# A change to a kernel

A Trainium2 kernel in Tile. Each change is traced through the code before it is run; then its result is given, and at the end why.

## The inputs

From the reference program:

~~~python
D_MODEL = 1024
BATCH = 1
SEQ = 2048
DEPTH = 2
CHUNK = 64
N_META = 16
EPS = 1e-6
N_EVEN = (DEPTH + 1) // 2
N_ODD = DEPTH // 2
CONV_W = 4
LRU_WIDTH = D_MODEL
LRU_BLOCKS = 4
LRU_BLOCK = LRU_WIDTH // LRU_BLOCKS
RG_LRU_C = 8.0
SSD_WIDTH = D_MODEL
SSD_HEAD_DIM = 64
SSD_HEADS = SSD_WIDTH // SSD_HEAD_DIM
SSD_GROUPS = 2
SSD_HPG = SSD_HEADS // SSD_GROUPS
SSD_STATE = 128
SSD_CHUNK = CHUNK
SSD_CONV_DIM = SSD_WIDTH + 2 * SSD_GROUPS * SSD_STATE
EVEN_SPLITS = (LRU_WIDTH, 2 * LRU_WIDTH, 2 * LRU_WIDTH + SSD_WIDTH,
               2 * LRU_WIDTH + SSD_WIDTH + SSD_CONV_DIM)
EVEN_IN = 2 * LRU_WIDTH + SSD_WIDTH + SSD_CONV_DIM + SSD_HEADS
EVEN_MIX = LRU_WIDTH + SSD_WIDTH
SB_HEADS = 16
SB_HEAD_DIM = D_MODEL // SB_HEADS
SB_WIDTH = SB_HEADS * SB_HEAD_DIM
SB_BLOCK = 128
ODD_IN = 4 * SB_WIDTH
kernel_name = 'hybrid_rglru_ssd_stickbreaking_meta'
~~~

The reference program's inputs, by name, type and shape:

~~~text
x: float32 [1, 2048, 1024]
meta: float32 [16, 1024]
even_norm: float32 [1, 1024]
even_w_in: float32 [1, 1024, 4624]
lru_conv_w: float32 [1, 4, 1024]
lru_conv_b: float32 [1, 1024]
lru_w_a: float32 [1, 4, 256, 256]
lru_b_a: float32 [1, 1024]
lru_w_x: float32 [1, 4, 256, 256]
lru_b_x: float32 [1, 1024]
lru_lambda: float32 [1, 1024]
ssd_conv_w: float32 [1, 4, 1536]
ssd_conv_b: float32 [1, 1536]
ssd_dt_bias: float32 [1, 16]
ssd_a_log: float32 [1, 16]
ssd_d: float32 [1, 16]
ssd_norm: float32 [1, 1024]
even_w_out: float32 [1, 2048, 1024]
odd_norm: float32 [1, 1024]
odd_w_in: float32 [1, 1024, 4096]
odd_w_out: float32 [1, 1024, 1024]
final_norm: float32 [1024]
~~~

## The kernel

This version passes the check below. Parts that the changes do not touch are left out, as marked.

~~~python
from contextlib import ExitStack
import concourse.bass as bass
import concourse.tile as tile
from concourse import mybir
from concourse.masks import make_identity
from concourse._compat import with_exitstack
F32 = mybir.dt.float32
F32R = mybir.dt.float32r
F16 = mybir.dt.float16
I32 = mybir.dt.int32
AF = mybir.ActivationFunctionType
ALU = mybir.AluOpType
AX = mybir.AxisListType
PSUM = bass.MemoryType.PSUM
DRAM = bass.MemoryType.DRAM
P = 128
D = 1024
KT = 8
NM = 16
SEQ = 2048
L = NM + SEQ
EPS = 1e-6
HEADS = 16
EXP_MASK = 0x7F800000
TILES = [(0, NM)] + [(NM + P * i, P) for i in range(SEQ // P)]
NT = len(TILES)
# ... lines 27 to 29 left out
def trunk_kernel(ctx: ExitStack, tc: tile.TileContext, a: dict, out: bass.AP, stop=None):
    nc = tc.nc
    V, S, G, T = nc.vector, nc.scalar, nc.gpsimd, nc.tensor
    def pool(name, bufs=1, side="left", space=None, stack=None):
        kw = dict(name=name, bufs=bufs, reuse_waits="tile")
        if space is not None:
            kw["space"] = space
        if side == "right":
            kw["side"] = "right"
        return (stack or ctx).enter_context(tc.tile_pool(**kw))
    dram = pool("dram", space=DRAM)
    const = pool("const")
    slab = pool("slab")
    small = pool("small", bufs=3)
    x, meta = a["x"], a["meta"]
    w_in0 = a["even_w_in"][0]
# ... lines 46 to 48 left out
    ya_d = dram.tile([2, P, KT, L], F16, name="ya_d")
    xbc_d = dram.tile([P, 12, L], F32, name="xbc_d")
    z_d = dram.tile([L, D], F32, name="z_d")
    ac_d = dram.tile([HEADS, NT, P], F32, name="ac_d")
    h1_d = dram.tile([L, D], F32, name="h1_d")
    o_d = dram.tile([P, KT, SEQ], F32, name="o_d")
    ident = const.tile([P, P], F32, name="ident")
    make_identity(nc, ident)
    ones = const.tile([P, P], F32, name="ones")
    V.memset(ones, 1.0)
    tri = const.tile([P, P], F32, name="tri")
    G.affine_select(out=tri, in_=ones, pattern=[[1, P]], compare_op=ALU.is_ge,
                    fill=0.0, base=0, channel_multiplier=-1)
    nhalf = const.tile([P, 1], F32, name="nhalf")
    V.memset(nhalf, -0.5)
    uh = slab.tile([P, KT, L], F16, name="uh")
    ul = slab.tile([P, KT, L], F16, name="ul")
    def rows(t):
        t0, n = TILES[t]
        return meta if t == 0 else x[0, t0 - NM:t0 - NM + n, :]
    def pow2_floor(dst, src):
        V.tensor_scalar(out=dst, in0=src, scalar1=1e-30, scalar2=None, op0=ALU.max)
        V.tensor_scalar(out=dst.bitcast(I32), in0=dst.bitcast(I32), scalar1=EXP_MASK,
                        scalar2=None, op0=ALU.bitwise_and)
    def rstd_of(ss, n, width, k=1.0):
        r = small.tile([P, 1], F32, name="rstd")
        V.tensor_scalar(out=r[:n], in0=ss[:n], scalar1=1.0 / (width * k * k),
                        scalar2=EPS / (k * k), op0=ALU.mult, op1=ALU.add)
        G.tensor_tensor(out=r[:n], in0=r[:n], in1=nhalf[:n], op=ALU.pow)
        return r
    def scaled_gain(p, src, name):
        row = p.tile([P, D], F32, name=name)
        nc.sync.dma_start(out=row, in_=src.rearrange("(o n) -> o n", o=1).to_broadcast([P, D]))
        m = small.tile([P, 1], F32, name="gm")
        V.tensor_reduce(out=m, in_=row, op=ALU.max, axis=AX.X, apply_absolute_value=True)
        p2 = small.tile([P, 1], F32, name="gp")
        pow2_floor(p2, m)
        r = small.tile([P, 1], F32, name="gr")
        V.reciprocal(out=r, in_=p2)
        V.tensor_scalar(out=row, in0=row, scalar1=r, scalar2=512.0, op0=ALU.mult, op1=ALU.mult)
# ... lines 89 to 101 stand in the diff
            self.groups, self.raws, self.ready = groups, {}, {}
        def load(self, i):
            if i >= len(self.groups):
                return
            src = self.groups[i]
            n = src.shape[1]
            raw = self.wp.tile([P, KT, self.width], F32, name="wraw", bufs=2)
            nc.sync.dma_start(out=raw[:, :, :n], in_=src.rearrange("(k p) c -> p k c", p=P))
            self.raws[i] = raw, n
        def scale(self, i):
            if i >= len(self.groups):
                return
            raw, n = self.raws[i]
            m = small.tile([P, 1], F32, name="wm")
            V.tensor_reduce(out=m, in_=raw[:, :, :n], op=ALU.max, axis=AX.XY, apply_absolute_value=True)
            ps = self.ps.tile([P, 1], F32, name="wps", tag="misc")
            T.matmul(ps, ones, m, start=True, stop=True)
            p2 = small.tile([P, 1], F32, name="wp2")
            pow2_floor(p2, ps)
            s = small.tile([P, 1], F32, name="ws")
            V.reciprocal(out=s, in_=p2)
            V.tensor_scalar(out=s, in0=s, scalar1=16384.0, scalar2=None, op0=ALU.mult)
            c = small.tile([P, 1], F32, name="wc", bufs=4)
            V.tensor_scalar(out=c, in0=p2, scalar1=self.inv_u, scalar2=1.0 / 16384.0,
                            op0=ALU.mult, op1=ALU.mult)
            self.ready[i] = s, c
        def split(self, i):
            if i >= len(self.groups):
                return
            raw, n = self.raws.pop(i)
            s, c = self.ready[i]
            hi = self.wp.tile([P, KT, self.width], F16, name="whi", bufs=2)
            lo = self.wp.tile([P, KT, self.width], F16, name="wlo", bufs=2)
            S.activation(out=hi[:, :, :n], in_=raw[:, :, :n], func=AF.Copy, scale=s)
            V.scalar_tensor_tensor(out=lo[:, :, :n], in0=raw[:, :, :n], scalar=s, in1=hi[:, :, :n],
                                   op0=ALU.mult, op1=ALU.subtract)
            self.ready[i] = hi, lo, c
        def take(self, i):
            return self.ready.pop(i)
    def mm3(ps, lhs, rhs, nk, start=True, stop=True):
        lh, ll = lhs
        rh, rl = rhs
        for k in range(nk):
            T.matmul(ps, lh(k), rh(k), start=start and k == 0, stop=False)
            T.matmul(ps, lh(k), rl(k), start=False, stop=False)
            T.matmul(ps, ll(k), rh(k), start=False, stop=stop and k == nk - 1)
    def softplus(p, xin, dst, n, rows_=P):
        shape = list(xin.shape)
        t = [p.tile([P] + shape[1:], F32, name=f"sp{n}{i}") for i in range(3)]
        e, s2, q = [v[:rows_] for v in t]
        V.scalar_tensor_tensor(out=e, in0=xin, scalar=-1.0, in1=xin, op0=ALU.mult, op1=ALU.max)
        S.activation(out=e, in_=e, func=AF.Exp, scale=-1.0)
        V.tensor_scalar(out=q, in0=e, scalar1=2.0, scalar2=None, op0=ALU.add)
        V.reciprocal(out=q, in_=q)
        V.tensor_tensor(out=e, in0=e, in1=q, op=ALU.mult)
        V.tensor_tensor(out=s2, in0=e, in1=e, op=ALU.mult)
        V.tensor_scalar(out=q, in0=s2, scalar1=1.0 / 17, scalar2=None, op0=ALU.mult)
        for d in (15, 13, 11, 9, 7, 5, 3):
            V.scalar_tensor_tensor(out=q, in0=q, scalar=1.0 / d, in1=s2, op0=ALU.add, op1=ALU.mult)
        V.scalar_tensor_tensor(out=q, in0=q, scalar=1.0, in1=e, op0=ALU.add, op1=ALU.mult)
        V.tensor_scalar(out=e, in0=xin, scalar1=0.0, scalar2=None, op0=ALU.max)
        V.scalar_tensor_tensor(out=dst, in0=q, scalar=2.0, in1=e, op0=ALU.mult, op1=ALU.add)
    prm = const.tile([P, KT, 9], F32, name="prm")
    scv = const.tile([P, 12, 5], F32, name="scv")
# ... lines 166 to 197 stand in the diff
            if src is not None:
                nc.sync.dma_start(out=pr[i:i + src.shape[0]], in_=src)
# ... lines 200 to 210 stand in the diff
        nl = p01.tile([P, KT], F32, name="nl")
        V.tensor_scalar(out=nl, in0=prm[:, :, 7], scalar1=-1.0, scalar2=None, op0=ALU.mult)
# ... lines 213 to 235 stand in the diff
            (lambda k: hi[:, k, h * P:(h + 1) * P], lambda k: lo[:, k, h * P:(h + 1) * P]),
            (lambda k: uh[:, k, c0:c0 + n], lambda k: ul[:, k, c0:c0 + n]), KT)
        return ps
    def conv_block(p, ps, c0, n, cvec, wv, bv, wlast, xprev, dst, defer):
        xin = p.tile([P, 3 + CW], F32, name="xin", bufs=3)
        S.activation(out=xin[:, 3:3 + n], in_=ps[:, :n], func=AF.Copy, scale=cvec)
        if xprev is None:
            V.memset(xin[:, 0:3], 0.0)
        else:
            px, pn = xprev
            V.tensor_copy(out=xin[:, 0:3], in_=px[:, pn:pn + 3])
        S.activation(out=dst[:, c0:c0 + n], in_=ps[:, :n], func=AF.Identity, scale=wlast, bias=bv)
        for j in range(3):
# ... lines 249 to 309 stand in the diff
            hi, lo, c = ready.pop(gi)
            lx = []
            for h in range(2):
                kt = 2 * j + h
                wl = small.tile([P, 1], F32, name="wl")
                V.tensor_scalar(out=wl, in0=prm[:, kt, 3:4], scalar1=c, scalar2=None, op0=ALU.mult)
                lxt = lr.tile([P, L], F32, name="lx", bufs=2)
                lx.append(lxt)
                xp = None
                for ci, (c0, n) in enumerate(CHUNKS):
                    ps = feature_chunk(hi, lo, h, c0, n)
                    xp = conv_block(lr, ps, c0, n, c, prm[:, kt, 0:3], prm[:, kt, 4:5], wl, xp, lxt, None)
                    if h == 0 and ci == 2:
                        prep_scale(gi + 1)
                        prep_split(gi + 1)
                        prep_load(gi + 2)
# ... lines 326 to 328 left out
            gi += 1
            hi, lo, c = ready.pop(gi)
            gw = []
            for nm in ("lru_w_a", "lru_w_x"):
                graw = lr.tile([P, 2, 256], F32, name="graw", bufs=1)
                nc.sync.dma_start(out=graw, in_=a[nm][0, j].rearrange("(k p) c -> p k c", p=P))
                gh = lr.tile([P, 2, 256], F32R, name="gh", bufs=2)
                gl = lr.tile([P, 2, 256], F32R, name="gl", bufs=2)
                S.activation(out=gh, in_=graw, func=AF.Copy)
                V.tensor_tensor(out=gl, in0=graw, in1=gh.bitcast(F32), op=ALU.subtract)
                gw.append((gh, gl))
            R = [lr.tile([P, L], F32, name="R", bufs=2) for _ in range(2)]
            I = [lr.tile([P, L], F32, name="I", bufs=2) for _ in range(2)]
            H = [lr.tile([P, L], F32, name="H", bufs=2) for _ in range(2)]
            for ci, (c0, n) in enumerate(CHUNKS):
                xh = lr.tile([P, 2, CW], F32R, name="xh", bufs=2)
                xl = lr.tile([P, 2, CW], F32R, name="xl", bufs=2)
                for h in range(2):
                    S.activation(out=xh[:, h, :n], in_=lx[h][:, c0:c0 + n], func=AF.Copy)
                    V.tensor_tensor(out=xl[:, h, :n], in0=lx[h][:, c0:c0 + n],
                                    in1=xh[:, h, :n].bitcast(F32), op=ALU.subtract)
                for h in range(2):
                    kt = 2 * j + h
                    for w, dst, bi in ((gw[0], R, 5), (gw[1], I, 6)):
                        ps = psA.tile([P, CW], F32, name="acc", bufs=5)
                        mm3(ps[:, :n],
                            (lambda k: w[0][:, k, h * P:(h + 1) * P], lambda k: w[1][:, k, h * P:(h + 1) * P]),
                            (lambda k: xh[:, k, :n], lambda k: xl[:, k, :n]), 2)
                        S.activation(out=dst[h][:, c0:c0 + n], in_=ps[:, :n], func=AF.Sigmoid,
                                     bias=prm[:, kt, bi:bi + 1])
                    V.tensor_tensor(out=I[h][:, c0:c0 + n], in0=I[h][:, c0:c0 + n],
                                    in1=lx[h][:, c0:c0 + n], op=ALU.mult)
            def chain(h, kt, R, I, H):
                q = lr.tile([P, L // 2], F32, name="q", bufs=1)
                yield
                S.activation(out=H[h], in_=R[h], func=AF.Tanh, scale=psp[:, kt:kt + 1])
                S.activation(out=R[h], in_=R[h], func=AF.Exp, scale=nsp[:, kt:kt + 1])
                yield
                for s in range(2):
                    sl_ = slice(s * L // 2, (s + 1) * L // 2)
                    S.activation(out=q, in_=R[h][:, sl_], func=AF.Square)
                    V.scalar_tensor_tensor(out=H[h][:, sl_], in0=q, scalar=1.0, in1=H[h][:, sl_],
                                           op0=ALU.add, op1=ALU.mult)
                    yield
                S.activation(out=H[h], in_=H[h], func=AF.Sqrt)
# ... lines 374 to 376 left out
                V.tensor_tensor_scan(out=H[h], data0=R[h], data1=I[h], initial=0.0,
                                     op0=ALU.mult, op1=ALU.add)
# ... lines 379 to 382 left out
            for h in range(2):
                kt = 2 * j + h
                for ci, (c0, n) in enumerate(CHUNKS):
                    ps = feature_chunk(hi, lo, h, c0, n)
                    sg = lr.tile([P, CW], F32, name="sg", bufs=2)
                    S.activation(out=sg[:, :n], in_=ps[:, :n], func=AF.Silu, scale=c)
                    V.tensor_tensor(out=H[h][:, c0:c0 + n], in0=H[h][:, c0:c0 + n], in1=sg[:, :n], op=ALU.mult)
                    if h == 0 and ci == 2:
                        prep_scale(gi + 1)
                        prep_split(gi + 1)
                        prep_load(gi + 2)
                m = small.tile([P, 1], F32, name="ym")
                V.tensor_reduce(out=m, in_=H[h], op=ALU.max, axis=AX.X, apply_absolute_value=True)
                p2 = small.tile([P, 1], F32, name="yp")
                pow2_floor(p2, m)
                s = small.tile([P, 1], F32, name="ysx")
                V.reciprocal(out=s, in_=p2)
                V.tensor_scalar(out=s, in0=s, scalar1=16384.0, scalar2=None, op0=ALU.mult)
                V.tensor_scalar(out=ysc[:, kt:kt + 1], in0=p2, scalar1=1.0 / 16384.0, scalar2=None, op0=ALU.mult)
                y16 = I[h].bitcast(F16)
                yh, yl = y16[:, 0:L], y16[:, L:2 * L]
                S.activation(out=yh, in_=H[h], func=AF.Copy, scale=s)
                V.scalar_tensor_tensor(out=yl, in0=H[h], scalar=s, in1=yh, op0=ALU.mult, op1=ALU.subtract)
                G.dma_start(out=ya_d[0, :, kt, :], in_=yh)
                G.dma_start(out=ya_d[1, :, kt, :], in_=yl)
# ... lines 408 to 413 stand in the diff
        for j in range(6):
            hi, lo, c = ready.pop(gi)
            for h in range(2):
                b = 2 * j + h
                wl = small.tile([P, 1], F32, name="wl")
                V.tensor_scalar(out=wl, in0=scv[:, b, 3:4], scalar1=c, scalar2=None, op0=ALU.mult)
                cv = xb.tile([P, L], F32, name="cv", bufs=2)
                xp = None
                for ci, (c0, n) in enumerate(CHUNKS):
                    ps = feature_chunk(hi, lo, h, c0, n)
                    xp = conv_block(xb, ps, c0, n, c, scv[:, b, 0:3], scv[:, b, 4:5], wl, xp, cv, None)
                    if h == 0 and ci == 2:
                        prep_scale(gi + 1)
                        prep_split(gi + 1)
                        prep_load(gi + 2)
                S.activation(out=cv, in_=cv, func=AF.Silu)
                G.dma_start(out=xbc_d[:, b, :], in_=cv)
            gi += 1
        woh = wo.tile([P, 16, D], F16, name="woh")
        wol = wo.tile([P, 16, D], F16, name="wol")
        wmx = small.tile([P, 16], F32, name="wmx")
        def wo_pass1(k):
            wr = xb.tile([P, D], F32, name="wr", bufs=3)
# ... lines 437 to 439 left out
        wst = const.tile([P, 16], F32, name="wst")
        woc = const.tile([P, 1], F32, name="woc")
        def wo_scale():
            m = small.tile([P, 1], F32, name="wm")
            V.tensor_reduce(out=m, in_=wmx, op=ALU.max, axis=AX.X)
            ps = psA.tile([P, 1], F32, name="wps", tag="misc")
            T.matmul(ps, ones, m, start=True, stop=True)
            p2 = small.tile([P, 1], F32, name="wp2")
            pow2_floor(p2, ps)
            s = small.tile([P, 1], F32, name="ws")
# ... lines 450 to 452 left out
        def wo_pass2(k):
            wr = xb.tile([P, D], F32, name="wr", bufs=3)
            nc.sync.dma_start(out=wr, in_=w_out0[k * P:(k + 1) * P, :])
            S.activation(out=woh[:, k, :], in_=wr, func=AF.Copy, scale=wst[:, k:k + 1])
            V.scalar_tensor_tensor(out=wol[:, k, :], in0=wr, scalar=wst[:, k:k + 1], in1=woh[:, k, :],
                                   op0=ALU.mult, op1=ALU.subtract)
        bg.extend([lambda k=k: wo_pass1(k) for k in range(16)])
        bg.append(wo_scale)
        bg.extend([lambda k=k: wo_pass2(k) for k in range(16)])
        for j in range(4):
            hi, lo, c = ready.pop(gi)
            for t in range(NT):
                t0, n = TILES[t]
                ps = psA.tile([P, CW], F32, name="acc", bufs=5)
                mm3(ps[:n, :256],
                    (lambda k: uh[:, k, t0:t0 + n], lambda k: ul[:, k, t0:t0 + n]),
                    (lambda k: hi[:, k, :], lambda k: lo[:, k, :]), KT)
                zt = xb.tile([P, 256], F32, name="zt", bufs=3)
                S.activation(out=zt[:n], in_=ps[:n, :256], func=AF.Silu, scale=c[:n])
                G.dma_start(out=z_d[t0:t0 + n, 256 * j:256 * j + 256], in_=zt[:n])
                if t == 8:
                    prep_scale(gi + 1)
                    prep_split(gi + 1)
                    prep_load(gi + 2)
                step(1)
            gi += 1
        while bg:
            step()
    sA.close()
    with ExitStack() as sb:
        pb = pool("pb", bufs=2, stack=sb)
        pb1 = pool("pb1", bufs=1, stack=sb)
        qb = pool("qb", bufs=1, space=PSUM, stack=sb)
        g1row, inv1 = scaled_gain(pb1, a["odd_norm"][0], "g1")
        stt = []
        for g in range(2):
# ... lines 489 to 495 stand in the diff
            return ap.rearrange("p (h d) -> p h d", d=64)
        B = {}
        def loads_a(t):
            t0, n = TILES[t]
            b = B[t] = {}
# ... lines 501 to 510 stand in the diff
            b = B[t]
            b["sz"] = pb.tile([P, D], F32, name="sz", bufs=1)
            nc.sync.dma_start(out=b["sz"][:n], in_=z_d[t0:t0 + n, :])
        def load_y(t):
            t0, n = TILES[t]
            b = B[t]
            b["ya"] = pb.tile([P, 2, KT, P], F16, name="ya", bufs=1)
            nc.sync.dma_start(out=b["ya"][:, 0, :, :n], in_=ya_d[0, :, :, t0:t0 + n])
            nc.sync.dma_start(out=b["ya"][:, 1, :, :n], in_=ya_d[1, :, :, t0:t0 + n])
        def load_h(t):
            t0, n = TILES[t]
            b = B[t]
            b["h"] = pb.tile([P, D], F32, name="h", bufs=1)
            nc.sync.dma_start(out=b["h"][:n], in_=rows(t))
        def s1(t):
            t0, n = TILES[t]
            b = B[t]
            xs = b["xs"]
            gps = qb.tile([P, 2, P], F32, name="gps", tag="gb")
            for g in range(2):
                T.matmul(gps[:n, g, :n], xs[:, 8 + g, :n], xs[:, 10 + g, :n], start=True, stop=True)
            gm = pb1.tile([P, 2, P], F32, name="gmk")
            V.tensor_tensor(out=gm[:n, :, :n], in0=gps[:n, :, :n],
                            in1=tri[:n, :n].unsqueeze(1).to_broadcast([n, 2, n]), op=ALU.mult)
            bps = qb.tile([P, 2, P], F32, name="bps", tag="gb")
            for g in range(2):
                T.transpose(bps[:n, g, :], xs[:, 8 + g, :n], ident)
            bt = b["bt"] = pb1.tile([P, 2, P], F32, name="bt")
            S.activation(out=bt[:n], in_=bps[:n], func=AF.Copy)
            X = b["X"] = pb1.tile([P, D], F32, name="X")
            for k0 in (0, 4):
                xps = qb.tile([P, 512], F32, name="tr", bufs=2)
                for k in range(4):
                    T.transpose(xps[:n, k * P:(k + 1) * P], xs[:, k0 + k, :n], ident)
                S.activation(out=X[:n, k0 * P:k0 * P + 512], in_=xps[:n], func=AF.Copy)
            xd = b["xd"] = pb1.tile([P, D], F32, name="xd")
            xe = b["xe"] = pb1.tile([P, D], F32, name="xe")
# ... lines 548 to 562 stand in the diff
            b = B[t]
            gs = slice(512 * g, 512 * g + 512)
            hs = slice(8 * g, 8 * g + 8)
            st = stt[g]
            yo = qb.tile([P, 512], F32, name="sac", bufs=3)
# ... lines 568 to 574 stand in the diff
            y = b["y"][:n, gs]
            G.tensor_tensor(out=v3(st), in0=v3(st), in1=bc(ela[:, t, hs], P, 8), op=ALU.mult)
            V.tensor_tensor(out=v3(y), in0=v3(yo[:n]), in1=bc(eac[:, t, hs], n, 8), op=ALU.mult)
            V.tensor_tensor(out=y, in0=y, in1=yd[:n], op=ALU.add)
            V.tensor_tensor(out=st, in0=st, in1=dsp, op=ALU.add)
# ... lines 580 to 594 stand in the diff
            if part == 0:
                b["ops"] = [qb.tile([P, 512], F32, name="ops%d" % h) for h in range(2)]
            y = b["ya"] if part == 0 else b["yb"]
            for h in range(2):
                hs = slice(512 * h, 512 * h + 512)
                mm3(b["ops"][h][:n],
                    (lambda k: y[:, 0, k, :n], lambda k: y[:, 1, k, :n]),
                    (lambda k: woh[:, 8 * part + k, hs], lambda k: wol[:, 8 * part + k, hs]),
                    KT, start=part == 0, stop=part == 1)
        def o_done(t):
            t0, n = TILES[t]
            b = B[t]
            h1 = b["h"]
            for h in range(2):
                hs = slice(512 * h, 512 * h + 512)
# ... lines 610 to 628 stand in the diff
                loads_a(t + 1)
            if 0 <= t - 1 < NT:
                o_part(t - 1, 0)
# ... lines 632 to 639 stand in the diff
            if t < NT:
                s2(t, 1)
                if t + 1 < NT:
                    load_z(t + 1)
            if 0 <= t - 1 < NT:
                o_done(t - 1)
            if t < NT:
                s3(t)
    sB.close()
    if stop == "B":
        for nm, t in (("ya", ya_d), ("xbc", xbc_d), ("z", z_d), ("h1", h1_d), ("ac", ac_d)):
            if "dbg_" + nm in a:
                nc.sync.dma_start(out=a["dbg_" + nm], in_=t)
        nc.sync.dma_start(out=a["dbg_uh"], in_=uh)
        nc.sync.dma_start(out=a["dbg_ul"], in_=ul)
        return
    with ExitStack() as sc:
        wp1 = pool("wp1", stack=sc)
        pc = pool("pc", stack=sc)
        qc = pool("qc", space=PSUM, stack=sc)
        onehot = pc.tile([P, 528], F32, name="onehot")
        V.memset(onehot[:, 0:400], 0.0)
        V.tensor_copy(out=onehot[:, 400:528], in_=ident)
# ... lines 663 to 665 left out
            def tile(self, shape, dt, name=None, tag=None):
                return qc.tile(shape, dt, name=name, tag="acc")
        groups = []
        for p in range(8):
            for i in (1, 2, 0, 3):
                groups.append(w_in1[:, D * i + P * p:D * i + P * p + P])
        prep = WPrep(wp1, PSWrap(), inv1, P, groups)
# ... lines 673 to 675 left out
        def split_ps(ps, shape, hname, lname, bufs=2):
            h = pc.tile([P] + shape, F16, name=hname, bufs=bufs)
            l = pc.tile([P] + shape, F16, name=lname, bufs=bufs)
            S.activation(out=h, in_=ps, func=AF.Copy, scale=DN)
            V.scalar_tensor_tensor(out=l, in0=ps, scalar=DN, in1=h, op0=ALU.mult, op1=ALU.subtract)
            return h, l
        def proj(p):
            yield lambda: p < 2 or done[p - 2] == 4
            d = pairs[p] = {"q": {}, "g": {}}
            gi = 4 * p
            if p == 0:
                prep.load(0)
                prep.load(1)
                prep.scale(0)
                prep.split(0)
            def ahead(i, stage):
                if stage == 0:
                    prep.load(i + 1)
                elif stage == 1:
                    prep.scale(i)
                else:
                    prep.split(i)
            d["k"] = kk = pc.tile([P, 2, L], F16, name="kk", bufs=2)
            def fchunk(hi, lo, c0, n, res):
                ps = qc.tile([P, 512], F32, name="acc")
                res.append(ps)
                for k0 in range(0, KT, 2):
                    mm3(ps[:, :n], (lambda k: hi[:, k0 + k, :], lambda k: lo[:, k0 + k, :]),
                        (lambda k: uh[:, k0 + k, c0:c0 + n], lambda k: ul[:, k0 + k, c0:c0 + n]), 2,
                        start=k0 == 0, stop=k0 == KT - 2)
                    yield
            hi, lo, ck = prep.take(gi)
            for ci, (c0, n) in enumerate(CHUNKS):
                res = []
                yield from fchunk(hi, lo, c0, n, res)
# ... lines 711 to 715 left out
                if ci < 3:
                    ahead(gi + 1, ci)
                yield
            hi, lo, cv = prep.take(gi + 1)
            d["v"] = vv = pc.tile([P, 2, NT, P], F16, name="vv", bufs=2)
# ... lines 721 to 723 left out
            for gix, tg in enumerate(([0], [1, 2, 3, 4], [5, 6, 7, 8], [9, 10, 11, 12], [13, 14, 15, 16])):
                ps = qc.tile([P, 4, P], F32, name="acc")
                for ti, t in enumerate(tg):
                    t0, n = TILES[t]
                    mm3(ps[:n, ti, :],
                        (lambda k: uh[:, k, t0:t0 + n], lambda k: ul[:, k, t0:t0 + n]),
                        (lambda k: hi[:, k, :], lambda k: lo[:, k, :]), KT)
                    yield
                vh, vl = vv[:n, 0, tg[0]:tg[-1] + 1, :], vv[:n, 1, tg[0]:tg[-1] + 1, :]
                S.activation(out=vh, in_=ps[:n, :len(tg), :], func=AF.Copy, scale=DN)
                V.scalar_tensor_tensor(out=vl, in0=ps[:n, :len(tg), :], scalar=DN, in1=vh,
                                       op0=ALU.mult, op1=ALU.subtract)
                if gix < 3:
                    ahead(gi + 2, gix)
                yield
            hi, lo, cq = prep.take(gi + 2)
# ... lines 740 to 744 left out
            for ci in range(4):
                c0 = NM + 512 * ci
                yield lambda: done[p - 1] >= ci
                res = []
                yield from fchunk(hi, lo, c0, 512, res)
                h = pc.tile([P, 512], F16, name="sth", bufs=2)
                qt = pc.tile([P, 3, 512], F16, name="qt", bufs=5)
                S.activation(out=h, in_=res[0], func=AF.Copy, scale=DN)
# ... lines 753 to 762 left out
            hi, lo, cg = prep.take(gi + 3)
# ... lines 764 to 775 left out
        def attn(p):
# ... lines 777 to 783 left out
            def zstep(u, hd, j, store):
                i, k0, w, diag = u
# ... lines 786 to 822 left out
            def tstep(u, sub, store):
                i, k0, w, diag = u
                off, kn, vt, jmin = sub
                r = []
                for hd in range(2):
                    tp = qc.tile([P, 512], F32, name="tp", bufs=2)
                    for j in range(jmin, 4):
                        T.transpose(tp[:kn, P * j:P * j + P], store[hd, j][:, off:off + kn], ident)
                    hi = pc.tile([P, 512], F16, name="hi", bufs=4)
                    lo = pc.tile([P, 512], F16, name="lo", bufs=4)
# ... lines 833 to 846 left out
            def subs_of(u):
                i, k0, w, diag = u
# ... lines 849 to 859 left out
            for ui, u in enumerate(units):
                i, k0, w, diag = u
# ... lines 862 to 913 left out
    with ExitStack() as se:
# ... lines 915 to 926 left out
        def d_load(t):
            ot = pe.tile([P, KT, P], F32, name="ot")
            nc.sync.dma_start(out=ot, in_=o_d[:, :, P * t:P * t + P])
            h1 = pe.tile([P, D], F32, name="hd")
# ... lines 931 to 937 left out
        for t in range(SEQ // P):
            h1, oh, ol = nxt
# ... lines 940 to 951 left out
            jk = pe.tile([P, D], F16, name="jke")
            ss = small.tile([P, 1], F32, name="sse")
# ... lines 954 to 980 left out
~~~

## The check

Each version is built for the chip and then run in the instruction-level simulator with its race detector on. The run must end, and the outputs must be finite and agree with the reference within bounds. A version can fail by a data race, a semaphore race, a deadlock, NaN or inf, wrong values, a read of memory that it has not written, or a refusal by the build. The simulator fills memory that was never written with NaN and refuses most reads of bytes that still belong to an earlier tile. Tile gives a tile its slot at its first write; tiles of one tag take their slots in the order in which the code first writes them, while other ready work may be reordered; a deadlock over slots is found when the kernel is built.

## Change 1, to the kernel above

~~~diff
--- before.py
+++ after.py
@@ -89,13 +89,6 @@
         inv = const.tile([P, 1], F32, name=name + "_inv")
         V.tensor_scalar(out=inv, in0=p2, scalar1=1.0 / 512.0, scalar2=None, op0=ALU.mult)
         return row, inv
-    def split_transposed(src, n, hi, lo, k0, c0, ps_pool, tag="tr"):
-        tr = ps_pool.tile([P, 4, P], F32, name=tag, bufs=2)
-        for k in range(4):
-            T.transpose(tr[:, k, :n], src[:n, k * P:(k + 1) * P], ident[:n, :n])
-        S.activation(out=hi[:, k0:k0 + 4, c0:c0 + n], in_=tr[:, :, :n], func=AF.Copy)
-        V.tensor_tensor(out=lo[:, k0:k0 + 4, c0:c0 + n], in0=tr[:, :, :n],
-                        in1=hi[:, k0:k0 + 4, c0:c0 + n], op=ALU.subtract)
     class WPrep:
         def __init__(self, wp, ps_pool, inv_u, width, groups):
             self.wp, self.ps, self.inv_u, self.width = wp, ps_pool, inv_u, width
@@ -166,32 +159,50 @@
     nsp = const.tile([P, KT], F32, name="nsp")
     psp = const.tile([P, KT], F32, name="psp")
     ysc = const.tile([P, 2 * KT], F32, name="ysc")
-    da = const.tile([P, NT, HEADS], F32, name="da")
-    dtt = const.tile([P, NT, HEADS], F32, name="dtt")
-    act = const.tile([P, NT, HEADS], F32, name="act")
-    eac = const.tile([P, NT, HEADS], F32, name="eac")
-    ela = const.tile([P, NT, HEADS], F32, name="ela")
-    dst_ = const.tile([P, NT, HEADS], F32, name="dst_")
-    dsk = const.tile([P, HEADS], F32, name="dsk")
+    def norm_transpose(p, src, n, t0, grow):
+        ss = small.tile([P, 1], F32, name="ss")
+        sh = p.tile([P, D], F16, name="sh")
+        S.activation(out=sh[:n], in_=src[:n], func=AF.Square, accum_out=ss[:n])
+        r = rstd_of(ss, n, D)
+        V.scalar_tensor_tensor(out=src[:n], in0=src[:n], scalar=r[:n], in1=grow[:n],
+                               op0=ALU.mult, op1=ALU.mult)
+        split_dma(p, sh, src, n, uh[:, :, t0:t0 + n], ul[:, :, t0:t0 + n])
+    def split_dma(p, sh, src, n, hi, lo):
+        sl = p.tile([P, D], F16, name="sl")
+        S.activation(out=sh[:n], in_=src[:n], func=AF.Copy)
+        V.tensor_tensor(out=sl[:n], in0=src[:n], in1=sh[:n], op=ALU.subtract)
+        nc.sync.dma_start_transpose(out=hi, in_=sh[:n])
+        nc.sync.dma_start_transpose(out=lo, in_=sl[:n])
+    groups = []
+    for j in range(4):
+        groups.append(w_in0[:, 256 * j:256 * j + 256])
+        groups.append(w_in0[:, 1024 + 256 * j:1280 + 256 * j])
+    groups.append(w_in0[:, 4608:4624])
+    for j in range(6):
+        groups.append(w_in0[:, 3072 + 256 * j:3328 + 256 * j])
+    for j in range(4):
+        groups.append(w_in0[:, 2048 + 256 * j:2304 + 256 * j])
     sA = ctx.enter_context(ExitStack())
     wp = pool("wp", stack=sA)
+    psA = pool("psA", bufs=1, space=PSUM, stack=sA)
     with ExitStack() as s0:
         p0 = pool("p0", bufs=3, side="right", stack=s0)
         p01 = pool("p01", bufs=1, side="right", stack=s0)
-        q0 = pool("q0", bufs=2, space=PSUM, stack=s0)
         g0row, inv0 = scaled_gain(p01, a["even_norm"][0], "g0")
+        prep = WPrep(wp, psA, inv0, 256, groups)
+        prep_load, prep_scale, prep_split = prep.load, prep.scale, prep.split
+        ready = prep.ready
         for t in range(NT):
             t0, n = TILES[t]
-            xt = p0.tile([P, D], F32, name="xt")
+            xt = p0.tile([P, D], F32, name="xt", bufs=4)
             nc.sync.dma_start(out=xt[:n], in_=rows(t))
-            jk = p0.tile([P, D], F32, name="jk", bufs=2)
-            ss = small.tile([P, 1], F32, name="ss")
-            S.activation(out=jk[:n], in_=xt[:n], func=AF.Square, accum_out=ss[:n])
-            r = rstd_of(ss, n, D)
-            V.scalar_tensor_tensor(out=xt[:n], in0=xt[:n], scalar=r[:n], in1=g0row[:n],
-                                   op0=ALU.mult, op1=ALU.mult)
-            for k0 in (0, 4):
-                split_transposed(xt[:, k0 * P:(k0 + 4) * P], n, uh, ul, k0, t0, q0, tag="tr")
+            if t == 1:
+                prep_load(0)
+            if t == 3:
+                prep_scale(0)
+                prep_split(0)
+            norm_transpose(p0, xt, n, t0, g0row)
+        prep_load(1)
         pr = p01.tile([9, D], F32, name="pr")
         for i, src in enumerate((a["lru_conv_w"][0], None, None, None, a["lru_conv_b"], a["lru_b_a"],
                                  a["lru_b_x"], a["lru_lambda"], a["ssd_norm"])):
@@ -200,11 +211,11 @@
         pq = p01.tile([5, 1536], F32, name="pq")
         nc.sync.dma_start(out=pq[0:4], in_=a["ssd_conv_w"][0])
         nc.sync.dma_start(out=pq[4:5], in_=a["ssd_conv_b"])
-        tp = q0.tile([P, KT, 9], F32, name="tp", tag="prm", bufs=1)
+        tp = psA.tile([P, KT, 9], F32, name="tp", tag="misc")
         for k in range(KT):
             T.transpose(tp[:, k, :], pr[:, k * P:(k + 1) * P], ident[:9, :9])
         V.tensor_copy(out=prm, in_=tp)
-        tq = q0.tile([P, 12, 5], F32, name="tq", tag="prm", bufs=1)
+        tq = psA.tile([P, 12, 5], F32, name="tq", tag="misc")
         for k in range(12):
             T.transpose(tq[:, k, :], pq[:, k * P:(k + 1) * P], ident[:5, :5])
         V.tensor_copy(out=scv, in_=tq)
@@ -213,23 +224,11 @@
         softplus(p01, nl, psp, "a")
         V.tensor_scalar(out=nsp, in0=psp, scalar1=-8.0, scalar2=None, op0=ALU.mult)
         V.tensor_scalar(out=psp, in0=psp, scalar1=8.0, scalar2=None, op0=ALU.mult)
-    psA = pool("psA", bufs=1, space=PSUM, stack=sA)
     bg = []
     def step(n=1):
         for _ in range(n):
             if bg:
                 bg.pop(0)()
-    groups = [w_in0[:, 4608:4624]]
-    for j in range(4):
-        groups.append(w_in0[:, 256 * j:256 * j + 256])
-        groups.append(w_in0[:, 1024 + 256 * j:1280 + 256 * j])
-    for j in range(6):
-        groups.append(w_in0[:, 3072 + 256 * j:3328 + 256 * j])
-    for j in range(4):
-        groups.append(w_in0[:, 2048 + 256 * j:2304 + 256 * j])
-    prep = WPrep(wp, psA, inv0, 256, groups)
-    prep_load, prep_scale, prep_split = prep.load, prep.scale, prep.split
-    ready = prep.ready
     def feature_chunk(hi, lo, h, c0, n):
         ps = psA.tile([P, CW], F32, name="acc", bufs=5)
         mm3(ps[:, :n],
@@ -249,61 +248,7 @@
             V.scalar_tensor_tensor(out=dst[:, c0:c0 + n], in0=xin[:, j:j + n], scalar=wv[:, j:j + 1],
                                    in1=dst[:, c0:c0 + n], op0=ALU.mult, op1=ALU.add)
         return xin, n
-    prep_load(0)
-    prep_load(1)
-    prep_scale(0)
-    prep_split(0)
-    prep_scale(1)
-    prep_split(1)
-    prep_load(2)
-    hi, lo, c = ready.pop(0)
-    dps = psA.tile([P, NT, HEADS], F32, name="dps", tag="misc")
-    for t in range(NT):
-        t0, n = TILES[t]
-        mm3(dps[:n, t, :],
-            (lambda k: uh[:, k, t0:t0 + n], lambda k: ul[:, k, t0:t0 + n]),
-            (lambda k: hi[:, k, :HEADS], lambda k: lo[:, k, :HEADS]), KT)
-    with ExitStack() as sd:
-        pd = pool("pd", side="right", stack=sd)
-        db = pd.tile([P, HEADS], F32, name="db")
-        al = pd.tile([P, HEADS], F32, name="al")
-        for dst, nm in ((db, "ssd_dt_bias"), (al, "ssd_a_log"), (dsk, "ssd_d")):
-            nc.sync.dma_start(out=dst, in_=a[nm].to_broadcast([P, HEADS]))
-        S.activation(out=al, in_=al, func=AF.Exp)
-        V.tensor_scalar(out=al, in0=al, scalar1=-1.0, scalar2=None, op0=ALU.mult)
-        V.memset(dtt[:, 0, :], 0.0)
-        V.memset(da[:, 0, :], 0.0)
-        for r0, ts_ in ((NM, slice(0, 1)), (P, slice(1, NT))):
-            nn = ts_.stop - ts_.start
-            xx = pd.tile([P, nn, HEADS], F32, name="xx%d" % nn)[:r0]
-            V.scalar_tensor_tensor(out=xx, in0=dps[:r0, ts_, :], scalar=c[:r0],
-                                   in1=db[:r0].unsqueeze(1).to_broadcast([r0, nn, HEADS]),
-                                   op0=ALU.mult, op1=ALU.add)
-            softplus(pd, xx, dtt[:r0, ts_, :], "b%d" % nn, r0)
-            V.tensor_tensor(out=da[:r0, ts_, :], in0=dtt[:r0, ts_, :],
-                            in1=al[:r0].unsqueeze(1).to_broadcast([r0, nn, HEADS]), op=ALU.mult)
-        daf = da.rearrange("p t h -> p (t h)")
-        cps = psA.tile([P, NT * HEADS], F32, name="cps", tag="misc")
-        T.matmul(cps, tri, daf, start=True, stop=True)
-        lps = psA.tile([P, NT * HEADS], F32, name="lps", tag="misc")
-        T.matmul(lps, ones, daf, start=True, stop=True)
-        actf = act.rearrange("p t h -> p (t h)")
-        V.tensor_copy(out=actf, in_=cps)
-        S.activation(out=eac.rearrange("p t h -> p (t h)"), in_=actf, func=AF.Exp)
-        S.activation(out=ela.rearrange("p t h -> p (t h)"), in_=lps, func=AF.Exp)
-        dsf = dst_.rearrange("p t h -> p (t h)")
-        V.tensor_tensor(out=dsf, in0=lps, in1=actf, op=ALU.subtract)
-        S.activation(out=dsf, in_=dsf, func=AF.Exp)
-        V.tensor_tensor(out=dsf, in0=dsf, in1=dtt.rearrange("p t h -> p (t h)"), op=ALU.mult)
-        for q in range(0, NT, 4):
-            m = min(4, NT - q)
-            aps = psA.tile([HEADS, 4, P], F32, name="aps", tag="misc")
-            for i in range(m):
-                T.matmul(aps[:, i, :], da[:, q + i, :], tri, start=True, stop=True)
-            asb = pd.tile([HEADS, 4, P], F32, name="asb")
-            S.activation(out=asb[:, :m, :], in_=aps[:, :m, :], func=AF.Copy)
-            G.dma_start(out=ac_d[:, q:q + m, :], in_=asb[:, :m, :])
-    gi = 1
+    gi = 0
     with ExitStack() as sl:
         lr = pool("lr", bufs=1, side="right", stack=sl)
         for j in range(4):
@@ -408,6 +353,65 @@
             gi += 1
     V.tensor_scalar(out=ysc[:, KT:], in0=prm[:, :, 8], scalar1=1.0 / 1024.0, scalar2=None, op0=ALU.mult)
     sB = ctx.enter_context(ExitStack())
+    dtp = pool("dtp", side="right", stack=sB)
+    da = dtp.tile([P, NT, HEADS], F32, name="da")
+    dtt = dtp.tile([P, NT, HEADS], F32, name="dtt")
+    act = dtp.tile([P, NT, HEADS], F32, name="act")
+    eac = dtp.tile([P, NT, HEADS], F32, name="eac")
+    ela = dtp.tile([P, NT, HEADS], F32, name="ela")
+    dst_ = dtp.tile([P, NT, HEADS], F32, name="dst_")
+    dsk = dtp.tile([P, HEADS], F32, name="dsk")
+    hi, lo, c = ready.pop(gi)
+    prep_scale(gi + 1)
+    prep_split(gi + 1)
+    prep_load(gi + 2)
+    gi += 1
+    dps = psA.tile([P, NT, HEADS], F32, name="dps", tag="misc")
+    for t in range(NT):
+        t0, n = TILES[t]
+        mm3(dps[:n, t, :],
+            (lambda k: uh[:, k, t0:t0 + n], lambda k: ul[:, k, t0:t0 + n]),
+            (lambda k: hi[:, k, :HEADS], lambda k: lo[:, k, :HEADS]), KT)
+    with ExitStack() as sd:
+        pd = pool("pd", side="right", stack=sd)
+        db = pd.tile([P, HEADS], F32, name="db")
+        al = pd.tile([P, HEADS], F32, name="al")
+        for dst, nm in ((db, "ssd_dt_bias"), (al, "ssd_a_log"), (dsk, "ssd_d")):
+            nc.sync.dma_start(out=dst, in_=a[nm].to_broadcast([P, HEADS]))
+        S.activation(out=al, in_=al, func=AF.Exp)
+        V.tensor_scalar(out=al, in0=al, scalar1=-1.0, scalar2=None, op0=ALU.mult)
+        V.memset(dtt[:, 0, :], 0.0)
+        V.memset(da[:, 0, :], 0.0)
+        for r0, ts_ in ((NM, slice(0, 1)), (P, slice(1, NT))):
+            nn = ts_.stop - ts_.start
+            xx = pd.tile([P, nn, HEADS], F32, name="xx%d" % nn)[:r0]
+            V.scalar_tensor_tensor(out=xx, in0=dps[:r0, ts_, :], scalar=c[:r0],
+                                   in1=db[:r0].unsqueeze(1).to_broadcast([r0, nn, HEADS]),
+                                   op0=ALU.mult, op1=ALU.add)
+            softplus(pd, xx, dtt[:r0, ts_, :], "b%d" % nn, r0)
+            V.tensor_tensor(out=da[:r0, ts_, :], in0=dtt[:r0, ts_, :],
+                            in1=al[:r0].unsqueeze(1).to_broadcast([r0, nn, HEADS]), op=ALU.mult)
+        daf = da.rearrange("p t h -> p (t h)")
+        cps = psA.tile([P, NT * HEADS], F32, name="cps", tag="misc")
+        T.matmul(cps, tri, daf, start=True, stop=True)
+        lps = psA.tile([P, NT * HEADS], F32, name="lps", tag="misc")
+        T.matmul(lps, ones, daf, start=True, stop=True)
+        actf = act.rearrange("p t h -> p (t h)")
+        V.tensor_copy(out=actf, in_=cps)
+        S.activation(out=eac.rearrange("p t h -> p (t h)"), in_=actf, func=AF.Exp)
+        S.activation(out=ela.rearrange("p t h -> p (t h)"), in_=lps, func=AF.Exp)
+        dsf = dst_.rearrange("p t h -> p (t h)")
+        V.tensor_tensor(out=dsf, in0=lps, in1=actf, op=ALU.subtract)
+        S.activation(out=dsf, in_=dsf, func=AF.Exp)
+        V.tensor_tensor(out=dsf, in0=dsf, in1=dtt.rearrange("p t h -> p (t h)"), op=ALU.mult)
+        for q in range(0, NT, 4):
+            m = min(4, NT - q)
+            aps = psA.tile([HEADS, 4, P], F32, name="aps", tag="misc")
+            for i in range(m):
+                T.matmul(aps[:, i, :], da[:, q + i, :], tri, start=True, stop=True)
+            asb = pd.tile([HEADS, 4, P], F32, name="asb")
+            S.activation(out=asb[:, :m, :], in_=aps[:, :m, :], func=AF.Copy)
+            G.dma_start(out=ac_d[:, q:q + m, :], in_=asb[:, :m, :])
     wo = pool("wo", side="right", stack=sB)
     with ExitStack() as sx:
         xb = pool("xb", bufs=1, stack=sx)
@@ -489,7 +493,6 @@
             st = pb1.tile([P, 512], F32, name="st%d" % g)
             V.memset(st, 0.0)
             stt.append(st)
-        jk = pb1.tile([P, D], F16, name="jkb")
         def bc(ap, n, m):
             return ap[:n].unsqueeze(2).to_broadcast([n, m, 64])
         def v3(ap):
@@ -501,10 +504,10 @@
             b["xs"] = pb.tile([P, 12, P], F32, name="xs", bufs=2)
             nc.sync.dma_start(out=b["xs"][:, :, :n], in_=xbc_d[:, :, t0:t0 + n])
             b["acr"] = []
-            for g in range(2):
-                acr = pb.tile([P, 8, P], F32, name="acr", bufs=3)
+            for g in range(4):
+                acr = pb.tile([P, 4, P], F32, name="acr", bufs=5)
                 nc.sync.dma_start(out=acr[:n, :, :n],
-                                  in_=ac_d[8 * g:8 * g + 8, t, :n].unsqueeze(0).to_broadcast([n, 8, n]))
+                                  in_=ac_d[4 * g:4 * g + 4, t, :n].unsqueeze(0).to_broadcast([n, 4, n]))
                 b["acr"].append(acr)
         def load_z(t):
             t0, n = TILES[t]
@@ -548,15 +551,15 @@
             G.tensor_tensor(out=v3(xd[:n]), in0=v3(X[:n]), in1=bc(dtt[:, t, :], n, HEADS), op=ALU.mult)
             G.tensor_tensor(out=v3(xe[:n]), in0=v3(X[:n]), in1=bc(dst_[:, t, :], n, HEADS), op=ALU.mult)
             G.tensor_tensor(out=v3(X[:n]), in0=v3(X[:n]), in1=bc(dsk, n, HEADS), op=ALU.mult)
-            for g in range(2):
+            for g in range(4):
                 acr = b["acr"][g]
-                for e in range(8):
-                    hh = 8 * g + e
+                for e in range(4):
+                    hh = 4 * g + e
                     V.tensor_scalar(out=acr[:n, e, :n], in0=acr[:n, e, :n], scalar1=act[:n, t, hh:hh + 1],
                                     scalar2=0.0, op0=ALU.subtract, op1=ALU.min)
                 S.activation(out=acr[:n, :, :n], in_=acr[:n, :, :n], func=AF.Exp)
                 V.tensor_tensor(out=acr[:n, :, :n], in0=acr[:n, :, :n],
-                                in1=gm[:n, g, :n].unsqueeze(1).to_broadcast([n, 8, n]), op=ALU.mult)
+                                in1=gm[:n, g // 2, :n].unsqueeze(1).to_broadcast([n, 4, n]), op=ALU.mult)
             b["y"] = pb1.tile([P, D], F32, name="y")
         def s2(t, g):
             t0, n = TILES[t]
@@ -568,7 +571,7 @@
             T.matmul(yo[:n], b["xs"][:, 10 + g, :n], st, start=True, stop=True)
             yd = qb.tile([P, 512], F32, name="sac", bufs=3)
             for e in range(8):
-                T.matmul(yd[:n, 64 * e:64 * e + 64], b["acr"][g][:n, e, :n],
+                T.matmul(yd[:n, 64 * e:64 * e + 64], b["acr"][2 * g + e // 4][:n, e % 4, :n],
                          b["xd"][:n, 512 * g + 64 * e:512 * g + 64 * e + 64], start=True, stop=True)
             dsp = qb.tile([P, 512], F32, name="sac", bufs=3)
             T.matmul(dsp, b["bt"][:n, g, :], b["xe"][:n, gs], start=True, stop=True)
@@ -580,15 +583,16 @@
             V.tensor_tensor(out=y, in0=y, in1=b["X"][:n, gs], op=ALU.add)
             V.tensor_tensor(out=y, in0=y, in1=b["sz"][:n, gs], op=ALU.mult)
             ss = small.tile([P, 1], F32, name="ssb")
-            S.activation(out=jk[:n, gs], in_=y, func=AF.Square, accum_out=ss[:n])
+            if g == 0:
+                b["sh"] = pb1.tile([P, D], F16, name="sh")
+            S.activation(out=b["sh"][:n, gs], in_=y, func=AF.Square, accum_out=ss[:n])
             r = rstd_of(ss, n, 512, 1024.0)
             S.activation(out=y, in_=y, func=AF.Copy, scale=r[:n])
         def s3(t):
             t0, n = TILES[t]
             b = B[t]
             b["yb"] = pb1.tile([P, 2, KT, P], F16, name="yb")
-            for k0 in (0, 4):
-                split_transposed(b["y"][:, k0 * P:k0 * P + 512], n, b["yb"][:, 0], b["yb"][:, 1], k0, 0, qb)
+            split_dma(pb1, b["sh"], b["y"], n, b["yb"][:, 0, :, :n], b["yb"][:, 1, :, :n])
         def o_part(t, part):
             t0, n = TILES[t]
             b = B[t]
@@ -610,19 +614,11 @@
                 V.scalar_tensor_tensor(out=h1[:n, hs], in0=b["ops"][h][:n], scalar=woc[:n], in1=h1[:n, hs],
                                        op0=ALU.mult, op1=ALU.add)
             nc.sync.dma_start(out=h1_d[t0:t0 + n, :], in_=h1[:n])
-            ss = small.tile([P, 1], F32, name="ssu")
-            S.activation(out=jk[:n], in_=h1[:n], func=AF.Square, accum_out=ss[:n])
-            r = rstd_of(ss, n, D)
-            V.scalar_tensor_tensor(out=h1[:n], in0=h1[:n], scalar=r[:n], in1=g1row[:n],
-                                   op0=ALU.mult, op1=ALU.mult)
-        def u_part(t):
-            t0, n = TILES[t]
-            for k0 in (0, 4):
-                split_transposed(B[t]["h"][:, k0 * P:k0 * P + 512], n, uh, ul, k0, t0, qb)
+            norm_transpose(pb1, h1, n, t0, g1row)
             del B[t]
         loads_a(0)
         load_z(0)
-        for t in range(NT + 2):
+        for t in range(NT + 1):
             if t < NT:
                 s1(t)
             if t + 1 < NT:
@@ -632,8 +628,6 @@
             if t < NT:
                 load_y(t)
                 s2(t, 0)
-            if 0 <= t - 2:
-                u_part(t - 2)
             if 0 <= t - 1 < NT:
                 load_h(t - 1)
                 o_part(t - 1, 1)
~~~

### Trace

1. The hunks in order:
- `split_transposed` goes, a TensorE transpose through PSUM tag `tr`.
- The seven dt tiles leave `const`. `norm_transpose` and `split_dma` arrive, with tags `sh` and `sl` in a passed pool and two DMA transposes. `groups` is built early with the 16-column group at index 8. `psA` opens before `p0` and `q0` goes. `xt` gets 4 slots and the prep of group 0 is interleaved.
- `tp` and `tq` move to `psA` tag `misc`.
- The old `groups` and `prep` code is removed.
- The dt block leaves the front and `gi` starts at 0.
- The dt block returns after the LRU loop, with pool `dtp` on the right side.
- `jkb` goes.
- `acr` becomes four tiles of `[P, 4, P]` with `bufs=5`, followed by `s1`'s loop, `s2`'s index, `b["sh"]` in `pb1`, and `s3` through `split_dma`.
- `o_done` calls `norm_transpose(pb1, ...)`. `u_part` goes, and the loop has NT + 1 = 18 trips.

2. Group order. Is each group ready when popped? Before the LRU loop: `prep_load(0)` at t=1, scale and split at t=3, then `prep_load(1)`. Trip gi=0 pops 0 and at `ci == 2` runs scale(1), split(1), load(2). gi=1 pops 1 and prepares 2. At gi=7 the calls are scale(8), split(8), load(9). The dt block pops 8, splits 9, loads 10 and moves to gi=9. Six conv groups are 9..14 and four z groups 15..18, 19 in all, matching `groups`. Group 8 is `w_in0[:, 4608:4624]`, n=16, and the read is `hi[:, k, :HEADS]`. Every pop finds a triple.

3. Weight slots. `whi` has two: split(9) takes the slot of group 7, whose matmuls all precede it, while group 8 keeps the other. `wraw` has two: load(10) takes the slot of group 8, split at gi=7. Neither wait points forward.

4. PSUM in phase A. `acc` is 5 banks and `misc` 1. `dps` is 17 * 16 * 4 = 1088 bytes and `tp` 288. wps(9) is written and read before `dps`; both `xx` reads of `dps` precede `cps`. `lps` is read by Exp and by the subtraction before `aps`. No holder of `misc` needs a later one.

5. Pool nesting. `p0` and `p01` close before `lr` opens on the right, and `lr` closes before `dtp`. `pd` stands above `dtp` and closes before `wo`. On the left, `xb` closes before `sA.close()`. Of the moved names, `dtt`, `act`, `eac`, `ela`, `dst_`, `dsk` are written in the dt block before `s1` and `s2` read them, and `dtp` lives until `sB.close()`. The order is last in, first out.

6. DMA transposes, legality. They are issued from `nc.sync`, which is HWDGE, write SBUF and carry F16. The Trainium skill's DMA page asks for a partition dimension that is a multiple of 16 and 32-byte alignment: n is 16 or 128, t0 is 0 or 16 + 128i, so starts are multiples of 32 bytes. The same page warns that transposes from different streams corrupt each other; all printed ones are on SP. No rule there is broken.

7. Front phase, slots of `sh` and `sl`. In `p0` both have three slots. Each call writes `sh` (Square), overwrites it by Copy, writes `sl`, then sends both. One call finishes with its pair before the next call's code, so three slots cycle without a circle. The Square output is scratch; the sum goes to fp32 `ss`.

8. `acr`. Trip t holds four tiles and `loads_a(t + 1)` asks for four more out of five. The first takes the spare; the others await `s2(t, 0)` and `s2(t, 1)`, which read `b["acr"][2 * g + e // 4]`. Those need `sz(t)`, loaded in the preceding trip, and nothing of acr(t+1). Head 8g+e maps to tile 2g+e//4, lane e%4, equal to `hh = 4 * g + e`; `gm[:n, g // 2]` gives the group. Bytes fall from 3 * 4096 to 5 * 2048.

9. Phase B, `sh` and `sl` in `pb1`, whose `bufs=1`. Can the two users of these tags overlap? `s2(t, 0)` allocates `b["sh"] = pb1.tile([P, D], F16, name="sh")`, written by Square. Its last readers are in `s3(t)`: `split_dma(pb1, b["sh"], ...)`. Between them `o_done(t - 1)` calls `norm_transpose(pb1, h1, ...)`, which does `sh = p.tile([P, D], F16, name="sh")`: same pool, same tag, one slot.

10. Trips by hand. t=0: sh from s2(0,0); no `o_done`, since t-1 = -1; `s3(0)` takes sl and finishes both. t=1: s2(1,0) writes b-sh(1) into the slot. `o_done(0)` wants norm-sh(0) by its Square, which must await the release of b-sh(1). That release needs `s3(1)`: the Copy into sh, the subtraction reading sh into `sl`, and the transpose.

11. Could `s3(1)` be reordered ahead and free the slot? Its Copy and first transpose touch only sh, y and yb; yb(0) is last read in `o_part(0, 1)`, already past. The subtraction writes s3-sl(1), tag `sl`, one slot. In code order norm-sl(0) of `o_done(0)` is first written before it, and tiles of one tag are first written in code order. norm-sl(0) is written by `V.tensor_tensor(out=sl[:n], in0=src[:n], in1=sh[:n], ...)`, reading norm-sh(0), which has no slot. The circle is: norm-sh(0) awaits release of b-sh(1); b-sh(1) awaits s3-sl(1); s3-sl(1) comes after norm-sl(0); norm-sl(0) needs norm-sh(0). No engine choice breaks it. A middle trip t=8 has the same circle with tiles 7 and 8; t=17 has no `s2` and would be free of it, but is never reached.

12. Remaining place: `uh` and `ul` are overwritten by `norm_transpose` in phase B. Their printed readers are phase A matmuls and later phase C, and the dependences are tracked. Nothing additional emerges. The front-phase prep, PSUM and pool moves close; the one-slot `sh`/`sl` pair in `pb1` does not, and it bites on every schedule at trip 1. The build is expected to find the slot cycle before any value is computed.

Verdict before the run: it deadlocks (chance of passing: 4 in 100).

### Result

The version deadlocked.

~~~text
DeadlockException: Deadlock detected!
Tile h_9345 (needed by I-9346, InstDMACopy from kernel.py::527) is waiting for a slot of tag 'h' (without tag= or offset=, a tile's tag is its name) of pool 'pb' (bufs=1); all of that tag's slots are held by h_9105.
Tile sh_9186 (needed by I-9187, InstActivation from kernel.py::165) is waiting for a slot of tag 'sh' (without tag= or offset=, a tile's tag is its name) of pool 'pb1' (bufs=1); all of that tag's slots are held by sh_9099.
Tile sz_9420 (needed by I-9421, InstDMACopy from kernel.py::516) is waiting for a slot of tag 'sz' (without tag= or offset=, a tile's tag is its name) of pool 'pb' (bufs=1); all of that tag's slots are held by sz_9180.
Tile y_9255 (needed by I-9333, InstTensorTensor from kernel.py::580) is waiting for a slot of tag 'y' (without tag= or offset=, a tile's tag is its name) of pool 'pb1' (bufs=1); all of that tag's slots are held by y_9015.
Tile acr_9264 (needed by I-9265, InstDMACopy from kernel.py::509) is waiting for a slot of tag 'acr' (without tag= or offset=, a tile's tag is its name) of pool 'pb' (bufs=5); all of that tag's slots are held by acr_9022, acr_9024, acr_9258, acr_9260, acr_9262.
Tile sac_9397 (needed by I-9398, InstMatmult from kernel.py::574) is waiting for a slot of tag 'sac' (without tag= or offset=, a tile's tag is its name) of pool 'qb' (bufs=3); all of that tag's slots are held by sac_9319, sac_9321, sac_9395.
Tile X_9453 (needed by I-9459, InstActivation from kernel.py::548) is waiting for a slot of tag 'X' (without tag= or offset=, a tile's tag is its name) of pool 'pb1' (bufs=1); all of that tag's slots are held by X_9213.
Tile bt_9451 (needed by I-9452, InstActivation from kernel.py::542) is waiting for a slot of tag 'bt' (without tag= or offset=, a tile's tag is its name) of pool 'pb1' (bufs=1); all of that tag's slots are held by bt_9211.
[cut]
~~~

## Trying a fix

Steps 10 and 11 found this. `sh_9186`, first written at line 165 by the Square of `o_done`'s `norm_transpose`, waits for `sh_9099`, the `b["sh"]` of `s2(t, 0)`, in the one slot of `pb1`. The report is cut; the other printed waits fit this circle.

~~~diff
--- before.py
+++ after.py
@@ -584,7 +584,5 @@
             V.tensor_tensor(out=y, in0=y, in1=b["sz"][:n, gs], op=ALU.mult)
             ss = small.tile([P, 1], F32, name="ssb")
-            if g == 0:
-                b["sh"] = pb1.tile([P, D], F16, name="sh")
-            S.activation(out=b["sh"][:n, gs], in_=y, func=AF.Square, accum_out=ss[:n])
+            S.activation(out=b["X"][:n, gs], in_=y, func=AF.Square, accum_out=ss[:n])
             r = rstd_of(ss, n, 512, 1024.0)
             S.activation(out=y, in_=y, func=AF.Copy, scale=r[:n])
@@ -593,5 +591,6 @@
             b = B[t]
             b["yb"] = pb1.tile([P, 2, KT, P], F16, name="yb")
-            split_dma(pb1, b["sh"], b["y"], n, b["yb"][:, 0, :, :n], b["yb"][:, 1, :, :n])
+            sh = pb1.tile([P, D], F16, name="sh")
+            split_dma(pb1, sh, b["y"], n, b["yb"][:, 0, :, :n], b["yb"][:, 1, :, :n])
         def o_part(t, part):
             t0, n = TILES[t]
~~~

The Square's discarded output goes to the half of `X` that `y` has just consumed. `sh(t)` now begins in `s3(t)`, after `o_done(t - 1)`, so both `sh` and `sl` pass from one complete `split_dma` to the next, without a circle. No bytes are added, whereas a second `sh` slot would cost 2048 per partition. `X` is released slightly later, but by its own trip. Values or transposes could still hide a second fault. Chance of passing: 84 in 100.

The patched version passed the check.

The run passed: the patch cures the circle, with `sh` and `sl` still at one slot each and the moved dt block, `acr` tiles and DMA transposes kept. In exchange, `X` stays held through the Square, and the Copy in `s3(t)` must wait until `o_done(t - 1)` has released `sh`. Neither hunk was tested alone. The patched version was not run on a chip.

## Why change 1 failed

The rule that decides the case is the stated one: a tile takes its slot at its first write, and tiles of one tag are first written in code order. A one-slot tile must therefore be releasable without work that stands behind a later tile of its tag.

Before the change `jkb` was one tile shared by every Square of phase B and never handed over, and `split_transposed` held its PSUM tile within one call.

On a chip. The build stops while the instructions are being ordered, so no program exists and nothing reaches a chip.

The trace in hindsight. The forecast was right. Steps 9 to 11 decided it. Step 8 holds: the remaining `acr` tiles "await `s2(t, 0)` and `s2(t, 1)`". Four are asked for with one spare, so three wait; `s2(t, 0)` frees two, and one more comes from `s2(t, 1)`. The message agrees: three new tiles and two old ones held the five slots. With the circle at trip 1 these are tiles of acr(3) and acr(2), so `s2(2, 0)` had run its `yd` matmuls, and the halt in `acr` is a consequence. The deadlocked run could not settle the DMA transposes; the patched version shows only that they clear the simulator.

To carry over. When a scratch tile becomes a named tile held from one stage of a software-pipelined loop to a later one, list every other user of that tag in the same pool that the code runs in between, including through shared helpers, and compare with `bufs`.
